# A change to a kernel

A Trainium2 kernel in Tile. Each change is traced through the code before it is run; then its result is given, and at the end why.

## The inputs

From the reference program:

~~~python
D_MODEL = 1024
BATCH = 1
SEQ = 1024
DEPTH = 2
CHUNK = 64
N_A_LAYERS = DEPTH // 2
N_B_LAYERS = DEPTH - N_A_LAYERS
A_HEADS = 8
A_HEAD_K = 128
A_HEAD_V = 128
A_QK_WIDTH = A_HEADS * A_HEAD_K
A_V_WIDTH = A_HEADS * A_HEAD_V
A_CONV = 4
A_CONV_WIDTH = 2 * A_QK_WIDTH + A_V_WIDTH
A_IN_WIDTH = 2 * A_QK_WIDTH + 2 * A_V_WIDTH + 2 * A_HEADS
B_HEADS = 16
B_HEAD_DIM = 64
B_WIDTH = B_HEADS * B_HEAD_DIM
LEFT_CHUNKS = 8
BAND = (LEFT_CHUNKS + 1) * CHUNK
REL_CLIP = 256
FFN_DIM = 2816
FFN_CONV = 3
EPS = 1e-6
NEG_INF = -1e30
kernel_name = "yoco_gdn_chunkattn_convffn"
_drawn_inputs = setup_inputs
def setup_inputs(seed: int = 0) -> dict:
    key = jax.random.key(seed)
    ks = jax.random.split(key, 22)
    def nrm(k, shape, scale):
        return jax.random.normal(k, shape, jnp.float32) * scale
    dt = jnp.exp(jax.random.uniform(ks[5], (N_A_LAYERS, A_HEADS), jnp.float32,
                                    minval=math.log(1e-3), maxval=math.log(1e-1)))
    return {
        "x": nrm(ks[0], (BATCH, SEQ, D_MODEL), 1.0),
        "a_norm": 1.0 + nrm(ks[1], (N_A_LAYERS, D_MODEL), 0.02),
        "a_w_in": nrm(ks[2], (N_A_LAYERS, D_MODEL, A_IN_WIDTH), D_MODEL ** -0.5),
        "a_conv": nrm(ks[3], (N_A_LAYERS, A_CONV, A_CONV_WIDTH), A_CONV ** -0.5),
        "a_A_log": jnp.log(jax.random.uniform(ks[4], (N_A_LAYERS, A_HEADS), jnp.float32, minval=1.0, maxval=16.0)),
        "a_dt_bias": dt + jnp.log(-jnp.expm1(-dt)),
        "a_out_norm": 1.0 + nrm(ks[6], (N_A_LAYERS, A_HEAD_V), 0.02),
        "a_w_out": nrm(ks[7], (N_A_LAYERS, A_V_WIDTH, D_MODEL), A_V_WIDTH ** -0.5),
        "kv_norm": 1.0 + nrm(ks[8], (D_MODEL,), 0.02),
        "w_kv": nrm(ks[9], (D_MODEL, 2 * B_WIDTH), D_MODEL ** -0.5),
        "b_norm": 1.0 + nrm(ks[10], (N_B_LAYERS, D_MODEL), 0.02),
        "b_w_q": nrm(ks[11], (N_B_LAYERS, D_MODEL, B_WIDTH), D_MODEL ** -0.5),
        "b_rel_bias": nrm(ks[12], (N_B_LAYERS, B_HEADS, 2 * REL_CLIP + 1), 0.1),
        "b_w_out": nrm(ks[13], (N_B_LAYERS, B_WIDTH, D_MODEL), B_WIDTH ** -0.5),
        "f_norm": 1.0 + nrm(ks[14], (DEPTH, D_MODEL), 0.02),
        "f_w_up": nrm(ks[15], (DEPTH, D_MODEL, 2 * FFN_DIM), D_MODEL ** -0.5),
        "f_conv": nrm(ks[16], (DEPTH, FFN_CONV, 2 * FFN_DIM), FFN_CONV ** -0.5),
        "f_conv_b": nrm(ks[17], (DEPTH, 2 * FFN_DIM), 0.01),
        "f_w_down": nrm(ks[18], (DEPTH, FFN_DIM, D_MODEL), FFN_DIM ** -0.5),
        "final_norm": 1.0 + nrm(ks[19], (D_MODEL,), 0.02),
    }
def setup_inputs(seed=0):
    import zlib
    import numpy as np
    out = dict(_drawn_inputs(seed))
    spreads = {}
    factors = {'a_out_norm': 4.458,
     'kv_norm': 8.0,
     'b_norm': 8.0,
     'b_rel_bias': 7.741,
     'f_norm': 2.961,
     'f_conv_b': 6.054,
     'final_norm': 2.838}
    for name, (base, spread) in spreads.items():
        noise = np.random.default_rng([zlib.crc32(name.encode()), seed]).standard_normal(out[name].shape)
        drawn = base * np.exp(spread * noise) if base else spread * noise
        out[name] = __import__('jax').numpy.asarray(drawn.astype(out[name].dtype))
    for name, factor in factors.items():
        out[name] = (out[name] * factor).astype(out[name].dtype)
    return out
~~~

## The kernel

This version passes the check below. Parts that the changes do not touch are left out, as marked.

~~~python
from collections import deque
from contextlib import ExitStack
import concourse.bass as bass
import concourse.tile as tile
from concourse import mybir
from concourse.masks import make_identity
from concourse._compat import with_exitstack
F32 = mybir.dt.float32
F32R = mybir.dt.float32r
I32 = mybir.dt.int32
AF = mybir.ActivationFunctionType
ALU = mybir.AluOpType
AX = mybir.AxisListType
P = 128
SEQ = 1024
KT = 8
HALF = 512
# ... lines 18 to 38 left out
):
    nc = tc.nc
    SB = dict(reuse_waits="tile")
    PS = dict(space=bass.MemoryType.PSUM, reuse_waits="tile")
    const = ctx.enter_context(tc.tile_pool(name="const", bufs=1))
    actp = ctx.enter_context(tc.tile_pool(name="actp", bufs=1))
    dram = ctx.enter_context(tc.tile_pool(name="dram", bufs=1, space=bass.MemoryType.DRAM))
# ... lines 46 to 57 left out
    g_kv = take(8)
    g_b = take(8)
# ... lines 60 to 63 left out
    ident = const.tile([P, P], F32, name="ident")
# ... lines 65 to 69 left out
    mm = nc.tensor.matmul
    def act_tiles(halves=(0, 1), into=None):
        xh, xl = into or ([[None, None] for _ in range(KT)], [[None, None] for _ in range(KT)])
        for k in range(KT):
            for s in halves:
                xh[k][s] = actp.tile([P, HALF], F32R, name=f"xh{k}_{s}", tag=f"xh{k}_{s}")
                xl[k][s] = actp.tile([P, HALF], F32R, name=f"xl{k}_{s}", tag=f"xl{k}_{s}")
        return xh, xl
    def split_w(raw, shape, fold=None, on_act=False):
# ... lines 79 to 87 left out
        hi = wp.tile(shape, F32R, name="whi", tag="whi")
        lo = wp.tile(shape, F32R, name="wlo", tag="wlo")
# ... lines 90 to 93 left out
    def load_w(src, c0, k0=0, nk=KT, w=P, fold=None, on_act=False):
        shape = [P, nk, w]
        raw = wp.tile(shape, F32, name="wraw", tag="wraw", bufs=2)
        nc.sync.dma_start(out=raw, in_=src[k0 * P : (k0 + nk) * P, c0 : c0 + w].rearrange("(k p) m -> p k m", p=P))
        return split_w(raw, shape, fold, on_act)
    def dense(ps, wt, wcol, rh, rl, ks, s, first=True, last=True):
        hi, lo = wt
        n = len(ks)
        for i, (kw, k) in enumerate(ks):
            st = first and i == 0
            sp = last and i == n - 1
            mm(ps, hi[:, kw, wcol : wcol + P], rh[k][s], start=st, stop=False)
            mm(ps, hi[:, kw, wcol : wcol + P], rl[k][s], start=False, stop=False)
            mm(ps, lo[:, kw, wcol : wcol + P], rh[k][s], start=False, stop=sp)
    def hs(s):
        return slice(s * HALF, (s + 1) * HALF)
    FULL = [(k, k) for k in range(KT)]
# ... lines 111 to 115 left out
        def mark(self, key):
            self.at[key] = self.now
# ... lines 118 to 179 left out
        def mark(self, key, t=None):
            super().mark(key)
            self.time[key] = self.T if t is None else t
        def when(self, *keys):
            return lambda: max([0.0, *(self.time[k] for k in keys)]) if all(k in self.time for k in keys) else None
        def add(self, rank, lock, cond, gen, ready=None):
            self.items.append([rank, lock, cond, gen, ready])
            self.items.sort(key=lambda it: it[0])
        def pe(self, n, dt=0.22):
            self.T += n * dt
        def on(self, e, cost, after=0.0):
            self.sums = getattr(self, "sums", {}); self.sums[e] = self.sums.get(e, 0) + cost + .05
            self.free[e] = max(self.free[e], self.T + 0.2, after if e != "G" else 0.0) + cost + 0.05
            return max(self.free[e], after + cost) + 0.1
        def later(self, t, f):
            if self.auto:
                f()
                return
            def go():
                f()
                return
                yield
            self.tick += 1
            self.add(0.5, ("later", self.tick), None, go(), t - self.slack)
        def bank(self):
            while self.aux[0][0] > self.T:
                yield min(self.aux[0][0], self.T + 1.0)
            self.aux.popleft()
            self.aux.append([1e9])
            return self.aux[-1]
# ... lines 210 to 281 left out
        wt = load()
        for s in range(2):
            ps = pacc.tile([P, HALF], F32, name="acc", tag="acc", bufs=3)
# ... lines 285 to 295 left out
    hp = wp = None
    def norm_steps(h, s, g, dst, keep=False, gap=False):
        run = env["run"](s) if "run" in env else None
        acc = run if run is not None else env["acc"](s)
        before = None
# ... lines 301 to 315 left out
        pss = env["aux"]("pss")
# ... lines 317 to 323 left out
        def low(t_, k):
            eng = (nc.gpsimd if k in (0, 1, 2, 3) else nc.vector) if keep and s == 1 else (nc.vector if k % 2 == 0 else nc.gpsimd)
            eng.tensor_tensor(dst[1][k][s], t_, dst[0][k][s].bitcast(F32), op=ALU.subtract)
# ... lines 327 to 329 left out
        before = None
# ... lines 331 to 342 left out
    wv = None
    def queue_out(w, h, n, soon, d_r, residual, early, start_need, late_need, g, alloc, begin, begin_need, both, delay):
        ks = FULL[:n]
# ... lines 346 to 406 left out
        tails = []
        acts, normed = [[[[None, None] for _ in range(KT)] for _ in range(2)] for _ in range(2)]
# ... lines 409 to 420 left out
    pacc = main_ps.enter_context(tc.tile_pool(name="pacc", bufs=3, **PS))
    pchain = main_ps.enter_context(tc.tile_pool(name="pchain", bufs=2, **PS))
    paux = main_ps.enter_context(tc.tile_pool(name="paux", bufs=2, **PS))
    pone = main_ps.enter_context(tc.tile_pool(name="pone", bufs=1, **PS))
    ctx_h = ExitStack()
    d_r0 = {(c, s, u): dram.tile([P, SEQ], F32, name=f"d_r0{c}{s}{u}") for c in range(2) for s in range(2) for u in range(2)}
    d_r1 = dram.tile([SEQ, SEQ], F32, name="d_r1")
# ... lines 428 to 432 left out
    with ExitStack() as ph:
        wp = ph.enter_context(tc.tile_pool(name="wp0", bufs=2, **SB))
        dp = ph.enter_context(tc.tile_pool(name="dp", bufs=1, **SB))
# ... lines 436 to 440 left out
        even, odd, upper = (dp.tile([P, 1], F32, name=n) for n in ("even", "odd", "upper"))
# ... lines 442 to 445 left out
        dq = early_dp.enter_context(tc.tile_pool(name="dq", bufs=1, side="right", **SB))
# ... lines 447 to 469 left out
        tiles = [0, 0]
        def units(s, wt, post):
            ps = pacc.tile([P, HALF], F32, name="acc", tag="acc", bufs=3)
# ... lines 473 to 483 left out
            raw = wp.tile([P, KT, P], F32, name="wraw", tag="wraw", bufs=2)
# ... lines 485 to 508 left out
        def project(m, dsts, key, store=None, n_from=0):
# ... lines 510 to 627 left out
            at = dp.tile([P, 4, P], F32, name="at", tag="at", bufs=4)
# ... lines 629 to 661 left out
            pv = paux.tile([P, HALF], F32, name="pv", tag="pa")
# ... lines 663 to 701 left out
        def merge(t, j):
            b = [slice(32 * i, 32 * i + 32) for i in range(4)]
            D = dq.tile([P, 8, 32], F32, name="D", tag="D", bufs=1)
# ... lines 705 to 712 left out
            T = dq.tile([P, 8, 32], F32, name="T", tag="T", bufs=1)
            X = dq.tile([P, 8, 32], F32, name="X", tag="X", bufs=1)
# ... lines 715 to 884 left out
        def turn_last(k, s, vv):
            yield from wait(("gate", k), ("acts", s))
# ... lines 887 to 896 left out
        def yz(k, s):
            yield from wait(("turned", k, s), ("z", k, s))
# ... lines 899 to 908 left out
            yield from wait(("acts", s))
# ... lines 910 to 917 left out
            (nc.vector if e == "D" else nc.gpsimd).tensor_tensor(acts[1][k][s], yt, acts[0][k][s].bitcast(F32), op=ALU.subtract)
            wv.mark(("act", k, s), wv.on(e, 0.95 if e == "D" else 1.35, t))
        def gate_z(hd):
            def post(s, ps):
                zt = dp.tile([P, HALF], F32, name="zt", tag="zt", bufs=3)
                nc.scalar.copy(zt, ps)
                nc.sync.dma_start(out=d_z[hd][s], in_=zt)
                wv.mark(("z", hd, s), wv.on("A", 0.6) + 4.15)
# ... lines 926 to 944 left out
        def turn_x(s, k0=0):
# ... lines 946 to 1030 left out
                ps = pacc.tile([P, HALF], F32, name="acc", tag="acc", bufs=3)
# ... lines 1032 to 1086 left out
            hp = ctx_h.enter_context(tc.tile_pool(name="hp", bufs=1, side="right", **SB))
# ... lines 1088 to 1097 left out
        def there(*keys):
            need = wv.when(*keys)
            return lambda: need() is not None and need() <= wv.T
        its = {}
        U16 = mybir.dt.uint16
        d_xt = dram.tile([2 * SEQ, SEQ], U16, name="d_xt")
        def turn_halves(b):
            st = dp.tile([P, SEQ], U16, name="xm", tag="xm", bufs=2)
            nc.sync.dma_start(out=st, in_=x.bitcast(U16)[:, b * P : (b + 1) * P], transpose=True)
            yield wv.T + 6.0
            nc.sync.dma_start(out=d_xt[b * P : (b + 1) * P], in_=st)
            yield wv.T + 6.0
        def out_tile(m, s):
            shape = [P, KT, P]
            raw = wp.tile(shape, F32, name="wraw", tag="wraw", bufs=2)
# ... lines 1113 to 1148 left out
        ORDER = [(w[0], int(w[1])) for w in "k2 k0 k1 k3 q2 q0 q1 k5 k4 q3 v0 v1 k6 v2 v3 k7 q4 q5 q6 q7 v5 v4 v6 v7".split()]
        wv = Flow()
        wv.brief, wv.early = True, 5
        wv.slack = 0.5
        wv.far = 4.0
# ... lines 1154 to 1163 left out
        xh, xl = act_tiles()
        with tc.manual_schedule(engines={mybir.EngineType.PE, mybir.EngineType.DVE, mybir.EngineType.Activation}):
            begin_input()
        with tc.manual_schedule(engines={mybir.EngineType.PE}):
            wv.fetch(0)
            wv.fetch(2)
        wv.auto = False
        with tc.manual_schedule(engines={mybir.EngineType.PE, mybir.EngineType.DVE, mybir.EngineType.Activation}):
            tails = []
            acts, normed = [[[[None, None] for _ in range(KT)] for _ in range(2)] for _ in range(2)]
            for b in range(16):
                wv.add(2, ("turned x", b % 2), wv.when(("out", 0, 0)), turn_halves(b))
            for t in range(4):
# ... lines 1177 to 1183 left out
                for j in range(2):
                    free = [("chain", t - 1, j)] if t > 0 else []
# ... lines 1186 to 1191 left out
            wv.add(0, "begin", wv.when(*[(w, hd, 1) for w in ("prep", "merged") for hd in range(4, 8)]), begin())
            wv.add(0, "room", wv.when(*[("out", hd, 1) for hd in range(4)], *[("in", hd) for hd in range(8)]), make_room())
            for n, (k, s) in enumerate([(k, 0) for k in range(8)] + [(k, 1) for k in range(4)]):
                wv.add(1.5 if s == 0 else 3, ("yz", n % 6), wv.when(*[("gram", hd, 1) for hd in range(4, 8)]), yz(k, s))
            for k in range(4, 8):
                wv.add(3, ("gate", k % 2), wv.when(("z", k, 1), *[("act", e, 0) for e in range(8)]), gate(k, 1))
            for s in range(2):
                for m in range(KT):
                    wv.dense.append((lambda: True, there("begun", *[("act", k, s) for k in range(KT)]), out_tile(m, s)))
# ... lines 1201 to 1219 stand in the diff
        tt = lambda eng, o, a, b, op: eng.tensor_tensor(o, a, b, op=op)
        d_c = d_r if layer == 0 else {(c, s, u): dram.tile([P, SEQ], F32, name=f"d_c{c}{s}{u}") for c in range(2) for s in range(2) for u in range(2)}
        d_e = [dram.tile([P, SEQ], F32, name=f"d_e{layer}_{u}") for u in range(2)]
        left, right = ExitStack(), ExitStack()
        tp = left.enter_context(tc.tile_pool(name=f"ft{layer}", bufs=1, **SB))
        wf = right.enter_context(tc.tile_pool(name=f"fw{layer}", bufs=1, side="right", **SB))
        wd = right.enter_context(tc.tile_pool(name=f"fd{layer}", bufs=1, side="right", **SB))
        ctx_x = ExitStack()
        xt = ctx_x.enter_context(tc.tile_pool(name=f"xt{layer}", bufs=1, **SB))
        NG = 9
        RINGS = dict(u=3, d=2, e=2)
        H = {'cut': ({(0, 1): (0, 0), (1, 0): (1, 0), (1, 1): (1, 1)}, {(0, 1): (0, 0), (1, 0): (0, 0), (1, 1): (1, 0)}), 'c0': ({(0, 0): 'gg', (0, 1): 'av', (1, 0): 'av', (1, 1): 'ag'}, {(0, 0): 'gg', (0, 1): 'gg', (1, 0): 'gg', (1, 1): 'ag'}), 'x': {('s', 7): (5, 1), ('h', 7): (6, 1.306), ('s', 6): (5, 1.466), ('h', 6): (6, 2.01), ('l', 7): (7, 2.004), ('l', 6): (7, 2.612), ('s', 5): (9, 2), ('h', 5): (9, 2.01), ('l', 5): (10, 2.406), ('s', 4): (11, 2), ('h', 4): (11, 2.918), ('l', 4): (12, 1.039)}, 'xl': {7: (), 6: (), 5: (), 4: ()}, 'beats': ({(0, 2): 1, (1, 0): 20}, {(1, 3): 1, (2, 0): 20}), 'first': [(1, 1), (1, 2), (2, 1), (1, 7), (2, 2), (1, 6), (1, 5), (2, 7), (1, 4), (1, 3), (2, 6), (2, 5), (2, 4), (2, 3), (3, 1)], 'o': (2, 3, 5, 7, 7, 9, 11), 'ops': {(3, 3): (0.5, 2.5, 'v'), (3, 4): (1, 2, 'v'), (3, 2): (0.5, 1.12, 'v'), (1, 3): (1.1, 3, 'v'), (2, 7): (1, 3, 'g'), (2, 6): (1.1, 2.5, 'g'), (1, 5): (1, 1.3, 'v'), (3, 7): (0.5, 1.7, 'v'), (2, 1): (0.5, 2.5, 'v'), (3, 5): (1, 3, 'g'), (3, 6): (1.1, 1.12, 'g')}, 'conv': {0: {'g0': (11, 3.208), 'v0': (12, 1.815), 'v1': (13, 2), 'v2': (14, 2.418), 'g1': (14, 0.401), 'g2': (15, 2.01), 's': (16, 0.011), 'm': (17, 2)}, 1: {'v0': (18, 1.304), 'v1': (18, 1.468), 'v2': (19, 2), 'g0': (19, 0.403), 'g1': (20, 0.913), 'g2': (21, 0.903), 's': (22, 1.6), 'm': (23, 1.311)}, 2: {'v0': (22, 1.164), 'v1': (25, 1.805), 'v2': (25, 2), 'g0': (24, 2.606), 'g1': (26, 0.906), 'g2': (27, 0.408), 's': (28, 1.6), 'm': (30, 1.805)}}, 'gp': {1: (18, 1.807), 2: (24, 1.602)}, 'mix': (0, 1)}
        seq, jobs = [], {}
        def at(i, f, rank=1):
            jobs.setdefault(max(i, 0), []).append((rank, f))
        def cut_high(src, ring, copy=nc.scalar.copy):
            hi, lo = [(wd if ring == "e" else wf).tile([P, HALF], F32R, name=ring + x, tag=ring + x, bufs=RINGS[ring]) for x in "hl"]
# ... lines 1237 to 1240 left out
        def cut(src, ring, copy=nc.scalar.copy):
            hi, lo = cut_high(src, ring, copy)
# ... lines 1243 to 1248 left out
        kc = [slice(k * P, (k + 1) * P) for k in range(4)]
        lo4, hi4 = range(4), range(4, 8)
        own = lambda ks, s: [(xs[0][k][s], xs[1][k][s]) for k in ks]
        more = lambda n: [tuple(xt.tile([P, HALF], F32R, name=f"x{n}{i}{k}", tag=f"x{n}{i}{k}") for i in "hl") for k in range(4)]
        X = {1: own(lo4, 0), 2: own(hi4, 0)}
        b = lambda k, s: h[k][:, hs(s)]
        def sums(n):
            for k in range(4):
                if n == 7:
                    tt(nc.vector, b(k, 1), b(4 + k, 1), b(k, 1), sub)
                elif n == 6:
                    tt(nc.vector, b(k, 0), b(k, 1), b(k, 0), add)
                elif n == 5:
                    tt(nc.vector, b(4 + k, 1), b(4 + k, 1), b(k, 0), sub)
                else:
                    tt(nc.vector, b(4 + k, 0), b(4 + k, 0), b(k, 0), sub)
        place = {7: lambda k: b(k, 1), 6: lambda k: b(k, 0), 5: lambda k: b(4 + k, 1), 4: lambda k: b(4 + k, 0)}
        def highs(n):
            if n == 7:
                X[7] = [tuple(actp.tile([P, HALF], F32R, name=f"x7{i}{k}", tag=f"x{i}{k}_1") for i in "hl") for k in range(4)]
            for k in range(4):
                nc.scalar.copy(X[n][k][0], place[n](k))
        def lows(n):
            for k in range(4):
                tt(nc.gpsimd if k in H["xl"][n] else nc.vector, X[n][k][1], place[n](k), X[n][k][0].bitcast(F32), sub)
        raw, ops = {}, {}
# ... lines 1275 to 1277 left out
        def load(j, q, t_=None):
            t_ = t_ or room(j, q)
            k0, m = 4 * (q % 10 - 1), j if q < 20 else FP + j
            nc.sync.dma_start(out=t_, in_=w_up[k0 * P : (k0 + 4) * P, m * P : (m + 1) * P].rearrange("(k p) m -> p k m", p=P))
            raw[j, q] = t_.rearrange("p k m -> p (k m)")
# ... lines 1283 to 1296 left out
        def operand(j, n, lo=True):
            a = lambda q: raw[j, q]
            left_sum(j, n)
            src = a({1: 11, 2: 12, 7: 21, 6: 21, 5: 11, 4: 22, 3: 12}[n])
            ops[j, n] = cut_high(src, "e" if (j, n) in H["first"][: H["mix"][layer]] else "u")
            if lo:
                cut_low(src, *ops[j, n], nc.gpsimd)
            return lambda eng: cut_low(src, *ops[j, n], eng)
        pre, conv_t, hid, keep, bank = {}, {}, {}, {}, {}
# ... lines 1306 to 1309 left out
        def taps(j, v, step, c0=0, c1=SEQ):
# ... lines 1311 to 1322 left out
        def silu(j, c0=0, c1=SEQ):
            nc.scalar.activation(conv_t[j, 0][:, c0:c1], conv_t[j, 0][:, c0:c1], AF.Silu)
        def gated(j, c0=0, c1=SEQ):
            tt(nc.vector, conv_t[j, 1][:, c0:c1], conv_t[j, 1][:, c0:c1], conv_t[j, 0][:, c0:c1], ALU.mult)
        def hidden(j, c0=0, c1=SEQ):
            if j not in hid:
                if j == FP - 1:
                    hid[j] = [fin.tile([P, SEQ], F32R, name=f"hid{i}", tag=f"hid{i}") for i in "hl"]
                else:
                    room_ = {18: (5, 6), 19: (7, 2), 20: (3, 4)}[j]
                    hid[j] = [hp.tile([P, SEQ], F32R, name=f"hid{i}", tag=f"h{layer + 1}_{n}") for n, i in zip(room_, "hl")]
# ... lines 1334 to 1336 left out
        def product(j, n):
            o = {2: 1, 4: 7, 3: 5}.get(n, n)
            if n == 1 and j < 3:
                bank[j, n] = pacc.tile([P, SEQ], F32, name="pu1", tag="d", bufs=2)[:, 0:HALF]
            elif o == n:
                bank[j, n] = pacc.tile([P, HALF], F32, name=f"pu{n}", tag="u", bufs=4)
            for k in range(4):
                triple(bank[j, o], ops[j, n], X[n][k], kc[k], o == n and k == 0, k == 3)
# ... lines 1345 to 1347 left out
                keep[j] = tp.tile([P, HALF], F32, name="keep", tag="keep", bufs=2)
# ... lines 1349 to 1351 left out
                keep[j, 7] = tp.tile([P, HALF], F32, name="keep7", tag="keep7")
# ... lines 1353 to 1372 left out
                keep[v] = tp.tile([P, HALF], F32, name="keep", tag="keep", bufs=2)
# ... lines 1374 to 1378 left out
        pos = {}
        ORDER = 1, 2, 5, 3, 6, 7, 4
        def step(key, f):
            pos[key] = len(seq)
            seq.append(f)
        ops0 = {}
        first_ps = {}
        for _ in range(2):
            pacc.tile([P, SEQ], F32, name="pu1", tag="d", bufs=2)
        def plain(i):
            def f():
                s, r, c = ((0, 0, 0), (0, 0, 1), (0, 1, 0), (0, 1, 1), (1, 0, 0), (1, 1, 0), (1, 0, 1), (1, 1, 1))[i]
                if c == 0:
                    first_ps[s, r] = pacc.tile([P, HALF], F32, name="pu0", tag="u", bufs=4)
                if i == 4:
                    X[3] = own(hi4, 1)
                x_ = own((lo4, hi4)[c], s)
                for k in range(4):
                    triple(first_ps[s, r], ops0[r, c], x_[k], kc[k], c == 0 and k == 0, c == 1 and k == 3)
                    for _ in range(H["beats"][layer].get((i, k), 0)):
                        next(tail, None)
            return f
# ... lines 1401 to 1403 left out
        first = H["first"]
        plan = first + [(j, n) for j in range(3, FP - 1) for n in (1, 7, 6, 5, 2, 4, 3) if (j, n) != (3, 1)]
# ... lines 1406 to 1422 left out
        end, fin_at = pc[7], pos["d", NG - 1, 4]
# ... lines 1424 to 1436 left out
        j_ = FP - 1
# ... lines 1438 to 1447 left out
        for q, t_ in zip((21, 22), late):
# ... lines 1449 to 1454 left out
        for (r, c), (i, rank) in H["cut"][layer].items():
# ... lines 1456 to 1458 left out
        X[6], X[5], X[4] = more("t2"), more("t1"), more("t4")
# ... lines 1460 to 1467 left out
        when = {
            j: [(i, (dict(v0=v0, v1=v1, v2=v2, g0=g0, g1=g1, g2=g2, s=silu, m=gated)[f],), r) for f, (i, r) in H["conv"][j].items()]
            for j in range(3)
        }
# ... lines 1472 to 1490 left out
            fin = right.enter_context(tc.tile_pool(name=f"fin{layer}", bufs=1, side="right", **SB))
# ... lines 1492 to 1561 left out
        for g in range(NG):
# ... lines 1563 to 1566 left out
            for n in ORDER:
# ... lines 1568 to 1575 left out
                at(p_[n] + 1, lambda g=g, n=n: drain(g, n), 0)
# ... lines 1577 to 1599 left out
        def cut_last(q):
            k, s = slots[q]
            hi, lo = [actp.tile([P, HALF], F32R, name=f"f{x}{q}", tag=f"x{x}{k}_{s}") for x in "hl"]
# ... lines 1603 to 1609 left out
        if layer == 0:
            def part(s, m, ks):
                def f():
                    if ks[0] == 0:
# ... lines 1614 to 1617 left out
                        else:
                            fps[s, m] = pacc.tile([P, HALF], F32, name="pf", tag="u", bufs=4)
                    for k in ks:
                        triple(fps[s, m], fw[m], [t_[:, hs(s)] for t_ in hid[k0 + k]], kc[k], k == 0, k == 3)
                        if (s, m, k) in ((1,5,3),(1,6,2)):
                            next(norms[0])
                return f
            def closing(s, m):
                def f():
# ... lines 1627 to 1633 stand in the diff
                            next(norms[0], None)
                return f
            for m in range(KT):
                step(("f", 0, m, 0), part(0, m, range(3)))
            for m in range(KT):
                step(("f", 0, m), part(0, m, range(3, 4)))
            for m in range(KT):
                step(("f", 1, m), part(1, m, range(4)))
# ... lines 1642 to 1644 left out
            def fin_h():
                for m in range(KT):
                    fh[m] = fin.tile([P, SEQ], F32, name=f"h{m}", tag=f"h{m}")
# ... lines 1648 to 1650 left out
                rooms = [x for _ in range(3) for x in ("uh", "ul")]
                def tmp():
                    rooms.append(rooms.pop(0))
                    return wf.tile([P, HALF], F32, name="nt", tag=rooms[-1], bufs=3)
                env["tmp"] = tmp
                env["acc"] = lambda s: wf.tile([P, HALF], F32, name="nacc", tag="dh", bufs=2)
                env["aux"] = lambda name: pacc.tile([P, SEQ], F32, name=name, tag="d", bufs=2)
            at(end, fin_h, 3)
        else:
            def load_t(t):
                fh[t] = fin.tile([P, SEQ], F32, name=f"ht{t}", tag=f"ht{t}")
# ... lines 1662 to 1765 left out
                        at(i + 5, lambda t=t, c=c, q=q: send_r(t, c, q), 3.9)
                        i += 5
        with tc.manual_schedule():
            for i in range(len(seq) + 8):
                for _, f in sorted(jobs.pop(i, ()), key=lambda j_: j_[0]):
                    f()
                if i < len(seq):
# ... lines 1773 to 1796 stand in the diff
    with ExitStack() as ph:
        odd = ctx_o.enter_context(tc.tile_pool(name="bp1", bufs=1, **SB))
        bp = ph.enter_context(tc.tile_pool(name="bp", bufs=1, **SB))
        for _ in range(3):
            bp.tile([P, HALF], F32, name="vt", tag="vt", bufs=3)
        early_bp = ExitStack()
        even = early_bp.enter_context(tc.tile_pool(name="bp0", bufs=1, side="right", **SB))
        kvs = {}
        lows = {}
        def q_low(i):
            if i not in lows:
                lows[i] = [(odd if i else even).tile([P, SEQ], F32R, name=f"qL{a}", tag=f"qL{a}", bufs=1) for a in range(2)]
                for a in range(2):
                    nc.gpsimd.memset(lows[i][a][64 - 64 * a : 128 - 64 * a].bitcast(F32), 0.0)
            return lows[i]
        wv = Flow()
# ... lines 1813 to 1828 stand in the diff
                for i in range(KT):
                    dense(ps, wt, 0, xh, xl, FULL[i : i + 1], s, first=i == 0, last=i == KT - 1)
                    if i < KT - 1:
# ... lines 1832 to 1839 stand in the diff
            def post_k(s, ps):
                if s == 0:
                    kv["k"] = [(odd if p % 2 else even).tile([P, SEQ], F32R, name="kA", tag="kA", bufs=2) for _ in range(2)]
                c, kA = hs(s), kv["k"]
                for a, (r, r2) in enumerate(own):
                    nc.scalar.copy(kA[a][r, c], ps[r])
                def low():
                    for a, (r, r2) in enumerate(own):
                        nc.vector.tensor_tensor(kA[a][r2, c], ps[r], kA[a][r, c].bitcast(F32), op=ALU.subtract)
                    wv.on("D", 1.56)
                wv.later(wv.on("A", 1.38), low)
            def post_q(s, ps):
                if s == 0:
                    kv["q"] = [(odd if p % 2 else even).tile([P, SEQ], F32R, name="qA", tag="qA", bufs=2) for _ in range(2)]
                    kv["ql"] = q_low(p % 2)
                c, qA, qL = hs(s), kv["q"], kv["ql"]
                for a, (r, r2) in enumerate(own):
                    nc.scalar.activation(qA[a][r, c], ps[r], AF.Copy, scale=0.125)
                def low():
                    for a, (r, r2) in enumerate(own):
                        nc.vector.scalar_tensor_tensor(qL[a][r, c], ps[r], 0.125, qA[a][r, c].bitcast(F32), op0=ALU.mult, op1=ALU.subtract)
                    for a, (r, r2) in enumerate(own):
                        nc.vector.tensor_copy(qA[a][r2, c], qA[a][r, c].bitcast(F32))
# ... lines 1863 to 1889 stand in the diff
                vs = [kv["v"][a][:, 4 * s : 4 * s + 4, :] for a in range(2)]
                vf = bp.tile([P, 4, P], F32, name="vf", tag="vf", bufs=1)
                m = vf.rearrange("p b c -> p (b c)").bitcast(U16).rearrange("p (c h) -> p c h", h=2)
                for i in range(2):
                    nc.scalar.copy(m[:, :, i], st[:, i].rearrange("p b c -> p (b c)"))
                yield max(wv.on("A", 1.44), 0) - wv.slack
                for a in range(2):
                    nc.scalar.copy(vs[a][:, :, 0:64], vf[:, :, 64 * a : 64 * a + 64])
                def low():
                    for a in range(2):
# ... lines 1900 to 1932 stand in the diff
        def bias_tile(hd):
            b = bp.tile([P, 640], F32, name="bt", tag="bt", bufs=3)
            src = bass.AP(b_bias.tensor, b_bias.offset + hd * 767, [[1, P], [1, 640]])
            nc.sync.dma_start(out=b, in_=src)
            nc.gpsimd.memset(b[0:64, 0:64], NEG)
            nc.gpsimd.memset(b[64:128, 576:640], NEG)
# ... lines 1939 to 1951 left out
        def score(u, kv, a, t, bt):
# ... lines 1953 to 1957 left out
            k0 = (t - nk + 1) * P
# ... lines 1959 to 1981 left out
        def score_run():
            for p, a, tp in units:
                yield from wait(("kq", p))
# ... lines 1985 to 2000 left out
        def turn_run():
            for p, a, tp in units:
                yield from wait(("sc", p, a, tp), *[("S", p, a, tp, i) for i in range(2)])
# ... lines 2004 to 2033 left out
                    def low(v=v, one=one, slot=slot, n=len(some)):
                        for s_, h_, l_ in v:
                            nc.vector.tensor_tensor(l_, s_, h_.bitcast(F32), op=ALU.subtract)
                        one[0] = slot[0] = wv.on("D", 0.08 * len(v) + 0.135 * n)
                    wv.later(t0, low)
                    yield
        def apply_run():
            left = sum(1 for _ in units)
            po = None
            while left:
# ... lines 2044 to 2048 left out
                if b0 == 0:
                    yield from wait(*[("v", p, s) for s in range(1 + tp // 2)])
# ... lines 2051 to 2066 left out
                    def add(po=po, tm=tm, p=p, a=a, tp=tp):
                        oT = oTs[p]
                        nc.vector.tensor_tensor(oT[64 * a : 64 * a + 64, tp * 256 : tp * 256 + 256], po[64:128, 0:256], tm, op=ALU.add)
                        po_free[0] = t = wv.on("D", 0.86)
                        close(p, a, tp, oT, t)
# ... lines 2072 to 2094 left out
        def early_o(k, s):
# ... lines 2096 to 2098 left out
            yield from wait(("acts", s))
# ... lines 2100 to 2115 left out
        NO = 6
# ... lines 2117 to 2182 left out
            def split(raw):
                hi = wp.tile(shape, F32R, name="whi", tag="whi")
                lo = wp.tile(shape, F32R, name="wlo", tag="wlo")
                nc.scalar.copy(hi, raw)
                for c in range(w_ // P):
                    nc.gpsimd.tensor_tensor(lo[:, :, kc(c)], raw[:, :, kc(c)], hi[:, :, kc(c)].bitcast(F32), op=ALU.subtract)
                wv.on("G", 1.89, wv.on("A", 0.80))
                wts.append((hi, lo))
# ... lines 2191 to 2203 left out
                def then(s=s, m=m):
                    nc.scalar.dma_start(out=d_r1[m * P : (m + 1) * P, hs(s)], in_=h[m][:, hs(s)])
                    if m == 0:
                        its[s] = norm_steps(h, s, g_f[:, 1], normed, keep=True, gap=s == 0)
                    next(its[s])
                    wv.on("D", 0.29, wv.on("A", 0.80))
                    if m == KT - 1:
                        if s == 1:
                            tails.append(its[s])
                        else:
                            wv.add(1.5, "normed", lambda t0=wv.T: t0 + 1.5, tail(its[s]))
# ... lines 2215 to 2254 left out
    def norm_out(t, ht, fin):
# ... lines 2256 to 2259 left out
        def go():
# ... lines 2261 to 2281 left out
                return
            nc.scalar.activation(jk, ht, AF.Square, accum_out=ss[:, 0:1])
            eps = epst
            nc.scalar.activation(ss[:, 1:2], ss[:, 0:1], AF.Sqrt, scale=1.0 / SEQ, bias=eps)
            yield
            nc.vector.reciprocal(ss[:, 1:2], ss[:, 1:2])
            for i in range(2):
# ... lines 2289 to 2295 stand in the diff
    import numpy as np
    def colv(a, n):
        return np.asarray(a).reshape(n, P).T
    c = [
        np.asarray(i["a_conv"])[0].reshape(4, 24, P).transpose(2, 1, 0).reshape(P, -1),
        np.asarray(i["f_conv"]).reshape(2, 3, 44, P).transpose(3, 0, 2, 1).reshape(P, -1),
        np.asarray(i["f_conv_b"]).reshape(2, 44, P).transpose(2, 0, 1).reshape(P, -1),
# ... lines 2303 to 2343 left out
~~~

## The check

Each version is built for the chip and then run in the instruction-level simulator with its race detector on. The run must end, and the outputs must be finite and agree with the reference within bounds. A version can fail by a data race, a semaphore race, a deadlock, NaN or inf, wrong values, a read of memory that it has not written, or a refusal by the build. The simulator fills memory that was never written with NaN and refuses most reads of bytes that still belong to an earlier tile. Tile gives a tile its slot at its first write; tiles of one tag take their slots in the order in which the code first writes them, while other ready work may be reordered; a deadlock over slots is found when the kernel is built. The race detector takes semaphore waits and drains, with what follows from them, as order. Queue order serves between TensorE's matmuls and transposes, except in the row-tile case below; on another engine it does not order a compute instruction's write after an earlier compute instruction's read, whatever the distance. It also counts as data races, when nothing orders them, two engines on one PSUM bank and 32-partition quadrant, reads included; two matmuls from different row tiles of one tiling mode into one bank and quadrant; and two Pool instructions in which different Q7 cores both read or both write the same 16 partitions, the cores being counted from each operand's start partition. A wait on an engine's compute instruction covers its earlier compute instructions. Most reads of SBUF or PSUM bytes last written under another tensor's name are refused, padding included.

## Change 1, to the kernel above

~~~diff
--- before.py
+++ after.py
@@ -1201,19 +1201,150 @@
             wv.run(lambda: not (wv.dense or wv.items or wv.late or wv.cur or wv.nxt))
             env["cut"] = 1
             del env["run"]
-    def two_tiles(wts, tail, then):
-        pss = [[pacc.tile([P, HALF], F32, name="acc", tag="u", bufs=4) for _ in range(2)] for _ in wts]
-        for s in range(2):
-            for n, (ps, wt) in enumerate(zip(pss, wts)):
-                for i in range(KT):
-                    dense(ps[s], wt, 0, xh, xl, FULL[i : i + 1], s, first=i == 0, last=i == KT - 1)
-                    if (n, i) in ((0, 6), (1, 3)):
-                        next(tail, None)
-                if (s, n) == (1, 0):
-                    then()
-            for _ in tail:
-                pass
-            yield pss
+    def first_halves(wts, tail):
+        pss = [pacc.tile([P, HALF], F32, name="acc", tag="u", bufs=4) for _ in wts]
+        for n, (ps, wt) in enumerate(zip(pss, wts)):
+            for i in range(KT):
+                dense(ps, wt, 0, xh, xl, FULL[i : i + 1], 0, first=i == 0, last=i == KT - 1)
+                if (n, i) in ((0, 6), (1, 3)):
+                    next(tail, None)
+        for _ in tail:
+            pass
+        return pss
+    def values(wts, pss, raw, load, fh, fin, wf, wd, d_vt, more):
+        sub, add = ALU.subtract, ALU.add
+        tt = lambda eng, o, a, b, op: eng.tensor_tensor(o, a, b, op=op)
+        seq, jobs, pos = [], {}, {}
+        def at(i, f, rank=1):
+            jobs.setdefault(max(i, 0), []).append((rank, f))
+        def step(key, f):
+            pos[key] = len(seq)
+            seq.append(f)
+        kc = [slice(k * P, (k + 1) * P) for k in range(4)]
+        b = lambda k, s: fh[k][:, hs(s)]
+        place = {7: lambda k: b(k, 1), 6: lambda k: b(k, 0), 5: lambda k: b(4 + k, 1), 4: lambda k: b(4 + k, 0)}
+        own = lambda ks, s: [(xh[k][s], xl[k][s]) for k in ks]
+        X = {1: own(range(4), 0), 2: own(range(4, 8), 0), 3: own(range(4, 8), 1)}
+        def new_x(n):
+            pool, tag = (fin, "h0 h1 h2 h3") if n == 5 else (hp, "h1_4 h1_5 h1_6 h1_7" if n == 6 else "h1_0 h1_1 h1_2 h1_3")
+            t_ = [pool.tile([P, SEQ], F32R, name=f"xsum{n}", tag=x) for x in tag.split()]
+            X[n] = [(t_[k // 2][:, hs(k % 2)], t_[2 + k // 2][:, hs(k % 2)]) for k in range(4)]
+        def sums(n):
+            for k in range(4):
+                if n == 7:
+                    tt(nc.vector, b(k, 1), b(4 + k, 1), b(k, 1), sub)
+                elif n == 6:
+                    tt(nc.vector, b(k, 0), b(k, 1), b(k, 0), add)
+                else:
+                    tt(nc.vector, place[n](k), place[n](k), b(k, 0), sub)
+        def highs(n):
+            new_x(n)
+            for k in range(4):
+                nc.scalar.copy(X[n][k][0], place[n](k))
+        def lows(n, k):
+            tt(nc.gpsimd if k % 2 else nc.vector, X[n][k][1], place[n](k), X[n][k][0].bitcast(F32), sub)
+        def fold(j, q):
+            k0 = 4 * (q % 10 - 1)
+            g = g_kv[:, k0 : k0 + 4].rearrange("p (k o) -> p k o", o=1).broadcast_to([P, 4, P])
+            t_ = raw[j, q].rearrange("p (k m) -> p k m", k=4)
+            tt(nc.gpsimd, t_, t_, g, ALU.mult)
+        ops, bank = {}, {}
+        def left_sum(j, n):
+            a = lambda q: raw[j, q]
+            if n == 7:
+                tt(nc.vector, a(21), a(11), a(21), sub)
+            elif n == 6:
+                tt(nc.vector, a(21), a(22), a(21), sub)
+            elif n == 5:
+                tt(nc.vector, a(11), a(21), a(11), add)
+            elif n == 3:
+                tt(nc.vector, a(12), a(12), a(21), sub)
+        def operand(j, n):
+            left_sum(j, n)
+            src = raw[j, {1: 11, 2: 12, 7: 21, 6: 21, 5: 11, 4: 22, 3: 12}[n]]
+            hi, lo = ops[j, n] = [wf.tile([P, HALF], F32R, name="u" + x, tag="u" + x, bufs=3) for x in "hl"]
+            nc.scalar.copy(hi, src)
+            tt(nc.gpsimd, lo, src, hi.bitcast(F32), sub)
+        def product(j, n):
+            o = {2: 1, 4: 7, 3: 5}.get(n, n)
+            if n == 7:
+                if j != 2:
+                    sevens.append(pacc.tile([P, SEQ], F32, name="pv7", tag="d", bufs=2))
+                bank[j, n] = sevens[-1][:, hs(int(j == 2))]
+            elif o == n:
+                bank[j, n] = pacc.tile([P, HALF], F32, name=f"pv{n}", tag="u", bufs=4)
+            (wh, wl), ps = ops[j, n], bank[j, o]
+            for k in range(4):
+                x_ = X[n][k]
+                mm(ps, wh[:, kc[k]], x_[0], start=o == n and k == 0, stop=False, skip_group_check=True)
+                mm(ps, wh[:, kc[k]], x_[1], start=False, stop=False, skip_group_check=True)
+                mm(ps, wl[:, kc[k]], x_[0], start=False, stop=k == 3, skip_group_check=True)
+        sevens = []
+        hid = [fin.tile([P, SEQ], F32, name=f"keep{x}", tag=f"hid{x}") for x in "hl"]
+        keep = {1: hid[0][:, hs(0)], 2: hid[0][:, hs(1)], 3: hid[1][:, hs(0)], (1, 7): hid[1][:, hs(1)]}
+        turn = [0]
+        def out(tile_, s, src):
+            turn[0] ^= 1
+            vt = wf.tile([P, 2, 4, P], mybir.dt.uint16, name="vt", tag=("dh", "dl")[turn[0]], bufs=2)
+            nc.scalar.copy(vt.rearrange("p h b t -> p h (b t)"), src.bitcast(mybir.dt.uint16).rearrange("p (t h) -> p h t", h=2))
+            nc.sync.dma_start(out=d_vt[2 * tile_ + s].rearrange("(h b c) t -> c h b t", h=2, b=4), in_=vt)
+        def added(tile_, s, p_, k_):
+            t_ = wd.tile([P, HALF], F32, name="vsum", tag="el", bufs=2)
+            tt(nc.vector, t_, p_, k_, add)
+            out(tile_, s, t_)
+        def after(j, n):
+            p_ = bank[j, {2: 1, 4: 7, 3: 5}.get(n, n)]
+            if n == 1:
+                nc.scalar.copy(keep[j], p_)
+            elif n == 2:
+                out(2 * j, 0, p_)
+            elif n == 6:
+                tt(nc.vector, keep[j], p_, keep[j], add)
+                if j > 1:
+                    keep[j, 7] = wd.tile([P, HALF], F32, name="keep7", tag="eh", bufs=2)
+                tt(nc.vector, keep[j, 7], bank[j, 7], keep[j], add)
+            elif n == 5:
+                added(2 * j + 1, 1, p_, keep[j, 7])
+            elif n == 4:
+                added(2 * j + 1, 0, p_, keep[j])
+            elif n == 3:
+                added(2 * j, 1, p_, keep[j])
+        seconds = []
+        def plain(n, i):
+            def f():
+                if i == 0:
+                    seconds.append(pacc.tile([P, HALF], F32, name="acc", tag="u", bufs=4))
+                dense(seconds[n], wts[n], 0, xh, xl, FULL[4 * i : 4 * i + 4], 1, first=i == 0, last=i == 1)
+            return f
+        for n in range(2):
+            for i in range(2):
+                step(("v", n, i), plain(n, i))
+            at(pos["v", n, 1] + 1, lambda n=n: out(n, 1, seconds[n]), 0)
+        plan = [(1, 1), (2, 1), (1, 2), (3, 1), (2, 2), (3, 2)] + [(j, n) for n in (7, 6) for j in range(1, 4)] + [(1, 5), (2, 5), (1, 3), (3, 5), (2, 3), (3, 3)] + [(j, 4) for j in range(1, 4)]
+        for j, n in plan:
+            step((j, n), lambda j=j, n=n: product(j, n))
+            at(pos[j, n] - 2, lambda j=j, n=n: operand(j, n), 1)
+            at(pos[j, n] + 1, lambda j=j, n=n: after(j, n), 0)
+        for n in range(2):
+            at(0, lambda n=n: out(n, 0, pss[n]), -1)
+        for f, n, i in ((sums, 7, 0), (highs, 7, 0), (sums, 6, 1), (highs, 6, 2), (sums, 5, 3), (sums, 4, 4), (highs, 5, 9), (highs, 4, 13)):
+            at(i, lambda f=f, n=n: f(n), 2)
+        for n, i in ((7, 3), (6, 6), (5, 10), (4, 14)):
+            for k in range(4):
+                at(i + k // 2, lambda n=n, k=k: lows(n, k), 2.5)
+        for j, i in ((1, -1), (2, 2), (3, 4)):
+            for q, d in ((11, 0), (12, 1), (21, 4), (22, 5)):
+                at(i + d, lambda j=j, q=q: fold(j, q), 0.5)
+        end = len(seq)
+        for f, i, r in more(end):
+            at(i, f, r)
+        with tc.manual_schedule():
+            for i in range(end + 2):
+                for _, f in sorted(jobs.pop(i, ()), key=lambda j_: j_[0]):
+                    f()
+                if i < end:
+                    seq[i]()
+        assert not jobs
     def ffn(layer, h, hp, xs, tail, d_r, last):
         w_up, w_dn = f_w_up[layer], f_w_down[layer]
         sub, add = ALU.subtract, ALU.add
@@ -1627,7 +1758,7 @@
                     tt(nc.vector, fh[m][:, hs(s)], fps[s, m], fh[m][:, hs(s)], add)
                     nc.sync.dma_start(out=d_h[m][:, hs(s)], in_=fh[m][:, hs(s)])
                     if m == 0:
-                        norms.append(norm_steps(fh, s, None, last))
+                        norms.append(norm_steps(fh, s, None, last, keep=True))
                     next(norms[s])
                     if s == 1 and m > 5:
                         for _ in range((2, 8)[m - 6]):
@@ -1773,24 +1904,56 @@
                     seq[i]()
         assert not jobs
         left.close()
-        return right, norms[1] if norms else None
+        return right, norms[1] if norms else None, (fh, fin, wf, wd)
     main_ps.close()
     main_ps = ctx.enter_context(ExitStack())
     pacc = main_ps.enter_context(tc.tile_pool(name="pacc1", bufs=1, **PS))
     env["aux"] = lambda name: pacc.tile([P, SEQ], F32, name=name, tag="d", bufs=2)
     d_h = [dram.tile([P, SEQ], F32, name=f"d_h{k}") for k in range(KT)]
     xb = ([[None, None] for _ in range(KT)], [[None, None] for _ in range(KT)])
-    ctx_f, tail0 = ffn(0, h, hp, normed, tails[0], d_r0, xb)
+    ctx_f, tail0, (fh, fin, wf, wd) = ffn(0, h, hp, normed, tails[0], d_r0, xb)
     ctx_o = ctx.enter_context(ExitStack())
     wp = ctx_o.enter_context(tc.tile_pool(name="wp1", bufs=2, **SB))
     xh, xl = xb
+    U16 = mybir.dt.uint16
+    d_vt = [dram.tile([2 * HALF, P], U16, name=f"d_vt{i}") for i in range(16)]
+    v_raw = {}
+    def load_v(j, q):
+        pool, tag, bufs = ((wf, f"r{q}", 1 if q == 12 else 2), (wd, "ay", 1) if q == 12 else (wf, f"r{q}", 2), (wd, f"a{q}", 1))[j - 1]
+        t_ = pool.tile([P, 4, P], F32, name=f"v{q}", tag=tag, bufs=bufs)
+        k0, m = 4 * (q % 10 - 1), 2 * j + (q > 20)
+        nc.sync.dma_start(out=t_, in_=w_kv[k0 * P : (k0 + 4) * P, 1024 + m * P : 1024 + (m + 1) * P].rearrange("(k p) m -> p k m", p=P))
+        v_raw[j, q] = t_.rearrange("p k m -> p (k m)")
+    def first_kq(end):
+        made = []
+        def load(src):
+            made.append([wp.tile([P, KT, P], F32, name="wraw", tag="wraw", bufs=2)])
+            nc.sync.dma_start(out=made[-1][0], in_=src[:, 0:P].rearrange("(k p) m -> p k m", p=P))
+        def fold(n, k):
+            raw = made[n][0]
+            nc.scalar.activation(raw[:, k], raw[:, k], AF.Copy, scale=(g_kv, g_b)[n][:, k : k + 1])
+        def high(n):
+            made[n] += [wp.tile([P, KT, P], F32R, name="w" + x, tag="w" + x) for x in ("hi", "lo")]
+            nc.scalar.copy(made[n][1], made[n][0])
+            ready.append(made[n][1:])
+        def low(n, c):
+            raw, hi, lo = made[n]
+            c = slice(2 * c, 2 * c + 2)
+            nc.gpsimd.tensor_tensor(lo[:, c], raw[:, c], hi[:, c].bitcast(F32), op=ALU.subtract)
+        for n in range(2):
+            yield lambda n=n: load((w_kv, b_w_q)[n]), 6 + n, 3
+            for k in range(KT):
+                yield lambda n=n, k=k: fold(n, k), 11 + 5 * n + k // 2, 2
+            yield lambda n=n: high(n), 15 + 5 * n, 2
+            for c in range(4):
+                yield lambda n=n, c=c: low(n, c), 15 + 5 * n + c, 2.5
     ready = []
-    def next_tile():
-        raw = wp.tile([P, KT, P], F32, name="wraw", tag="wraw", bufs=2)
-        nc.sync.dma_start(out=raw, in_=w_kv[:, 1024 : 1024 + P].rearrange("(k p) m -> p k m", p=P))
-        ready.append(split_w(raw, [P, KT, P], fold=g_kv))
-    first = two_tiles([load_w(w_kv, 0, fold=g_kv, on_act=True), load_w(b_w_q, 0, fold=g_b, on_act=True)], tail0, next_tile)
-    next(first)
+    v_wts = [load_w(w_kv, 1024 + n * P, fold=g_kv, on_act=True) for n in range(2)]
+    for j in range(1, 4):
+        for q in (11, 12, 21, 22):
+            load_v(j, q)
+    v_pss = first_halves(v_wts, tail0)
+    values(v_wts, v_pss, v_raw, load_v, fh, fin, wf, wd, d_vt, first_kq)
     ctx_f.close()
     ctx_h.close()
     d_o = [dram.tile([P, SEQ], F32, name=f"d_o{k}") for k in range(KT)]
@@ -1813,16 +1976,12 @@
         wv.slack = 0.22
         wv.far = 5.79
         def kv_tile(src, c0, g, post):
-            if ready:
-                wt = ready.pop()
-                yield
-            else:
-                shape = [P, KT, P]
-                raw = wp.tile(shape, F32, name="wraw", tag="wraw", bufs=2)
-                nc.sync.dma_start(out=raw, in_=src[:, c0 : c0 + P].rearrange("(k p) m -> p k m", p=P))
-                yield
-                wt = split_w(raw, shape, fold=g)
-                wv.on("G", 3.61, wv.on("A", 0.89, wv.on("G", 2.6)))
+            shape = [P, KT, P]
+            raw = wp.tile(shape, F32, name="wraw", tag="wraw", bufs=2)
+            nc.sync.dma_start(out=raw, in_=src[:, c0 : c0 + P].rearrange("(k p) m -> p k m", p=P))
+            yield
+            wt = split_w(raw, shape, fold=g)
+            wv.on("G", 3.61, wv.on("A", 0.89, wv.on("G", 2.6)))
             yield
             for s in range(2):
                 ps = pacc.tile([P, HALF], F32, name="acc", tag="acc", bufs=3)
@@ -1832,8 +1991,6 @@
                         yield
                 post(s, ps)
                 yield
-        U16 = mybir.dt.uint16
-        d_vt = [dram.tile([2 * HALF, P], U16, name=f"d_vt{i}") for i in range(4)]
         def queue_kv(p):
             own = [(slice(64 * a, 64 * a + 64), slice(64 - 64 * a, 128 - 64 * a)) for a in range(2)]
             kv = kvs[p] = {}
@@ -1863,27 +2020,14 @@
                     t = wv.on("D", 3.30)
                     if s == 1:
                         wv.mark(("kq", p), t)
+                    if p == 7:
+                        act_tiles((s,), acts)
+                        wv.mark(("acts", s))
                 wv.later(wv.on("A", 0.30), low)
-            def turn(s, vt):
-                slot = yield from wv.bank()
-                pv = pB.tile([P, 4, P], F32, name="pvt", tag="pt", bufs=2)
-                for t in range(4):
-                    nc.tensor.transpose(pv[:, t], vt[:, t * P : (t + 1) * P], ident)
-                wv.pe(4, 0.02)
-                views = [(kv["v"][a][:, 4 * s : 4 * s + 4, :], pv[:, :, 64 * a : 64 * a + 64]) for a in range(2)]
-                for vs, src in views:
-                    nc.scalar.copy(vs[:, :, 0:64], src)
-                slot[0] = 1e9
-                def low():
-                    for vs, src in views:
-                        nc.vector.tensor_tensor(vs[:, :, 64:128], src, vs[:, :, 0:64].bitcast(F32), op=ALU.subtract)
-                    slot[0] = t = wv.on("D", 0.48)
-                    wv.mark(("v", p, s), t)
-                wv.later(wv.on("A", 0.64), low)
-            def turn_halves(s, vt):
-                d = d_vt[(2 * p + s) % 4]
-                nc.sync.dma_start(out=d.rearrange("(h b c) t -> c h b t", h=2, b=4), in_=vt)
-                yield wv.T + 5.57
+            def turn_halves(s):
+                if s == 0:
+                    kv["v"] = [(odd if p % 2 else even).tile([P, 8, P], F32R, name="V", tag="V", bufs=2) for _ in range(2)]
+                d = d_vt[2 * p + s]
                 st = bp.tile([P, 2, 4, P], U16, name="vu", tag="vu", bufs=1)
                 nc.sync.dma_start(out=st.rearrange("p h b c -> p (h b c)"), in_=d, transpose=True)
                 yield wv.T + 6.0
@@ -1900,33 +2044,19 @@
                         nc.vector.tensor_tensor(vs[a][:, :, 64:128], vf[:, :, 64 * a : 64 * a + 64], vs[a][:, :, 0:64].bitcast(F32), op=ALU.subtract)
                     wv.mark(("v", p, s), wv.on("D", 0.61))
                 wv.later(wv.on("A", 0.46), low)
-            def post_v(s, ps):
-                if s == 0:
-                    kv["v"] = [(odd if p % 2 else even).tile([P, 8, P], F32R, name="V", tag="V", bufs=2) for _ in range(2)]
-                if p >= 1:
-                    vt = bp.tile([P, 2, 4, P], U16, name="vt", tag="vt", bufs=3)
-                    nc.scalar.copy(vt.rearrange("p h b t -> p h (b t)"), ps.bitcast(U16).rearrange("p (t h) -> p h t", h=2))
-                    wv.add(1, ("turn", 0), lambda t0=wv.on("A", 1.1): t0, turn_halves(s, vt))
-                    if p == 7:
-                        act_tiles((s,), acts)
-                        wv.mark(("acts", s))
-                    return
-                vt = bp.tile([P, HALF], F32, name="vt", tag="vt", bufs=3)
-                nc.scalar.copy(vt, ps)
-                t0 = wv.on("A", 0.68)
-                wv.add(1.5, "turn", lambda: t0 - wv.slack, turn(s, vt))
-                if p == 7:
-                    act_tiles((s,), acts)
-                    wv.mark(("acts", s))
+            for s in range(2):
+                wv.add(1, ("turn", 0), wv.when(*([("o", p - 2)] if p > 1 else [])), turn_halves(s))
             if p == 0:
-                pss = next(first)
-                for post, ps in zip((post_k, post_q), pss):
-                    for s in range(2):
-                        post(s, ps[s])
-            for n, (src, c0, g, post) in enumerate(((w_kv, p * P, g_kv, post_k), (b_w_q, p * P, g_b, post_q), (w_kv, 1024 + p * P, g_kv, post_v))):
-                if p > 0 or n == 2:
-                    free = [] if p < 2 else [(("scored", "o")[n == 2], p - 2)]
-                    wv.dense.append((lambda: True, there(*free), kv_tile(src, c0, g, post)))
+                wts = ready[:]
+                for s in range(2):
+                    for post, wt in zip((post_k, post_q), wts):
+                        ps = pacc.tile([P, HALF], F32, name="acc", tag="u", bufs=4)
+                        dense(ps, wt, 0, xh, xl, FULL, s)
+                        post(s, ps)
+                return
+            for src, g, post in ((w_kv, g_kv, post_k), (b_w_q, g_b, post_q)):
+                free = [] if p < 2 else [("scored", p - 2)]
+                wv.dense.append((lambda: True, there(*free), kv_tile(src, p * P, g, post)))
         def there(*keys):
             need = wv.when(*keys)
             return lambda: need() is not None and need() <= wv.T
@@ -2289,7 +2419,7 @@
                 nc.vector.scalar_tensor_tensor(ht[:, hs(i)], ht[:, hs(i)], ss[:, 1:2], g_fin[0][:, hs(i)], op0=ALU.mult, op1=ALU.mult)
                 nc.sync.dma_start(out=out[t * P : (t + 1) * P, hs(i)], in_=ht[:, hs(i)])
         return go()
-    ctx_f, _ = ffn(1, h, hp, normed, tails[0], d_r1, norm_out)
+    ctx_f, _, _ = ffn(1, h, hp, normed, tails[0], d_r1, norm_out)
     ctx_f.close()
     ctx_h.close()
 def _lay(i):
~~~

### Trace

1. Diff, hunk by hunk.
 - `two_tiles` becomes `first_halves` (PSUM tag `u`) and `values`, a seven-product scheme for V tiles 2 to 7. `values` uses PSUM tags `u` and `d`, wf tags `uh/ul/dh/dl`, wd tags `eh/el`, fin tags `h0..h3`/`hidh/hidl`, and hp tags `h1_0..h1_7`.
 - `norm_steps` in `closing` gains `keep=True`. `ffn` returns `(fh, fin, wf, wd)`.
 - `d_vt` grows to 16 DRAM tiles. `load_v` fills `v_raw`. `first_kq` prepares the first K and Q weights into `ready`.
 - `kv_tile` loses its `ready` branch. `turn` and `post_v` go, and `turn_halves` now reads `d_vt[2 * p + s]` alone.
 - At `p == 0`, `queue_kv` runs `dense` into tag `u`. The last `ffn` call unpacks three values.

2. PSUM slots of tag `u` (4 of one bank each). `first_halves` takes slots 0 and 1, and `seconds` takes 2 and 3. The plan starts at step 4: (1,1)=4, (2,1)=5, (1,2)=6, (3,1)=7, (2,2)=8, (3,2)=9, 7s at 10 to 12, 6s at 13 to 15, (1,5)=16, (2,5)=17, (1,3)=18, (3,5)=19, (2,3)=20, (3,3)=21, 4s at 22 to 24; end is 25.
 - `out(n, 0, pss[n])` is emitted at 0, and `out(n, 1, seconds[n])` at 2 and 4. pv1 for j=1 (step 4) takes slot 0, j=2 slot 1, j=3 (step 7) slot 2.
 - pv6 j=1 (13) takes slot 3. j=2 (14) takes slot 0, read by `after(1,2)` at 7. j=3 takes slot 1.
 - pv5 j=1 (16) takes slot 2, whose last reader is `after(3,2)` at 10. The later ones wait on readers at 15 and 16. Each reader is emitted before the write that reuses its slot, so no cycle forms.
 - Tag `d`: two tiles of two banks. j=1 and j=2 share one, in different banks; j=3 takes the second. The total is 8 banks, which fits.

3. Weight ring `uh/ul`, bufs 3: `operand` is emitted at pos-2. At step 8 the operand for position 10 is written while those for 8 and 9 are live, and position 7's product has been emitted. Three slots suffice.

4. Are the folds before their uses? For j=1, 11 and 12 fold at 0, 21 at 3 and 22 at 4; the first operands come at 2 and 4, (1,7) at 8. For j=3, 11 folds at 4 and is used at 5; 12 folds at 5 and is used at 7; 21 folds at 8 and is used at 10; 22 folds at 9, with first use (3,6) at 13. All in time. The last job is `after(3,4)` at 25, inside `range(end + 2)`, so `assert not jobs` holds on the printed keys; `first_kq` reaches 23.

5. Activation buffers. X7 and X4 share `h1_0..h1_3`: X7 is last read by product (3,7) at 12 and X4 is written from 13. X5 is written at 9 into `h0..h3`, the room of `fh[0..3]`. Those are last read by `sums(4)` at 4 and `lows(6)` at 6 and 7, while `highs(5)` reads `fh[4..7]`. That closes. Who put the normalised rows into `fh` lies in left-out lines of `norm_steps` under `keep`.

6. The right operands, with B11=(0..3, s0), B21=(4..7, s0), B12=(0..3, s1), B22=(4..7, s1).
 - `sums(7)`: B22-B12 = T3. `sums(6)`: T3+B11 = T2.
 - `sums(5)`: B22-T2 = B12-B11 = T1. `sums(4)`: B21-T2 = -T4.
 In-place reuse is safe: `sums(6)` reads T3 without changing it, and `lows(7)` at 3 and 4 reads that place.

7. The left operands. `load_v` gives 11 and 12 as output tile 2j with k halves 0 and 1, and 21 and 22 as tile 2j+1. `tt(eng, o, a, b, op)` yields a op b, as `lows` confirms (value minus its high part).
 - n=7: `tt(nc.vector, a(21), a(11), a(21), sub)` gives A11-A21 = S3.
 - n=6: `tt(nc.vector, a(21), a(21), a(22), sub)` gives S3-A22 = A11-A21-A22.
 - n=5: `a(11) = a(21) + a(11)`. n=3: `a(12) = a(12) - a(21)`.
 Does n=6 carry the sign that the sums need? Winograd's S2 is A21+A22-A11, so the buffer holds -S2.

8. Test against the outputs, for j=1.
 - `after(j,6)` sets keep = P1 + p6, with p6 = (-S2)·T2. The needed U2 is P1 + S2·T2. Could the later steps absorb the sign?
 - C11: P1+P2 in bank 1, correct.
 - Product 5 uses A11-S2 = 2A11-A21-A22 where S1 = A21+A22 is needed. Product 3 uses A12+S2 where A12-S2 is needed.
 - C21 = bank 7 + keep = S3T3 - A22T4 + P1 - S2T2.
 Take scalars: A11=1, the other A zero; B11=1, the other B zero. S3=1, the buffer after n=6 is 1, T3=0, T2=1, T1=-1, X4=-1.
 P1=1, p6=1, keep=2, keep7=2. Product 4 is 0·(-1)=0, so C21=0+2=2. The true C21 is A21B11+A22B21=0.
 With S2=-1 the buffer would give keep=0 and C21=0. The sign is not absorbed.

9. Check the remaining outputs of the same example: the n=5 operand is 1+1=2, p5=2·(-1)=-2, C22=keep7-2=0, which is right here only by chance. Product 3's operand is 0-1=-1 against B22=0, so C12=-2+2=0. With A22=1 and B11=1 alone: S3=0, buffer -1, T2=1, p6=-1, keep=-1, and C21=keep+A22·(B21-T2)=-1-1=-2 where 0 is true. In general two of the four blocks of V tiles 2 to 7 differ by terms as large as the values themselves.

10. Other places. `vt` at 2·4·128 two-byte items is 2 KiB, the size of a [P,512] fp32 tile. `turn_halves` reads `d_vt[2 * p + s]`, written by `out(tile_, s, …)` with the same index and rearrangement. ScalarE reads PSUM as 16-bit at element-aligned starts, which the Trainium skill's PSUM page permits. GpSimd operands (`fold`, `operand` low, `lows`) are all SBUF. The pool behind `pacc` at the `p == 0` use of tag `u` is `pacc1`.

11. Ranking. The slots, rings, folds and index bounds close on the printed lines. The operand order in `left_sum` at n=6 is certain on every schedule and yields finite numbers: attention heads fed by V tiles 2 to 7 use wrong values, far outside rounding. The forecast is a run that ends and disagrees with the reference.

Verdict before the run: it gives wrong values (chance of passing: 4 in 100).

### Result

The version passed the check. It also gave the right result on a Trainium2 chip.

## Why change 1 passed

A near version deadlocked:

~~~text
DeadlockException: Deadlock detected!
Tile uh_13692 (needed by I-13694, InstTensorCopy from kernel.py::1264) is waiting for a slot of tag 'uh' (without tag= or offset=, a tile's tag is its name) of pool 'fw0' (bufs=3); all of that tag's slots are held by uh_13617, uh_13641, uh_13665.
If the tiles on a line above must be live at the same time, raise bufs= for their tag or give some of them another tag.
  line 2462, in kernel: with _tile.TileContext(nc) as tc:
~~~

From that version to this one (the hunks that bear on the fault; 6 others are left out):

~~~diff
--- before.py
+++ after.py
@@ -1313,16 +1321,16 @@
                 step(("v", n, i), plain(n, i))
             at(pos["v", n, 1] + 1, lambda n=n: out(n, 1, seconds[n]), 0)
-        plan = [(1, 1), (2, 1), (1, 2), (3, 1), (2, 2), (3, 2)] + [(j, n) for j in range(1, 4) for n in (7, 6, 5, 4, 3)]
+        plan = [(1, 1), (2, 1), (1, 2), (3, 1), (2, 2), (3, 2)] + [(j, n) for n in (7, 6) for j in range(1, 4)] + [(1, 5), (2, 5), (1, 3), (3, 5), (2, 3), (3, 3)] + [(j, 4) for j in range(1, 4)]
         for j, n in plan:
             step((j, n), lambda j=j, n=n: product(j, n))
-            at(pos[j, n] - 3, lambda j=j, n=n: operand(j, n), 1)
+            at(pos[j, n] - 2, lambda j=j, n=n: operand(j, n), 1)
             at(pos[j, n] + 1, lambda j=j, n=n: after(j, n), 0)
         for n in range(2):
             at(0, lambda n=n: out(n, 0, pss[n]), -1)
-        for i, (f, n) in enumerate(((sums, 7), (highs, 7), (sums, 6), (highs, 6), (sums, 5), (highs, 5), (sums, 4), (highs, 4))):
-            at(i + i // 2, lambda f=f, n=n: f(n), 2)
-        for i, n in enumerate((7, 6, 5, 4)):
+        for f, n, i in ((sums, 7, 0), (highs, 7, 0), (sums, 6, 1), (highs, 6, 2), (sums, 5, 3), (sums, 4, 4), (highs, 5, 9), (highs, 4, 13)):
+            at(i, lambda f=f, n=n: f(n), 2)
+        for n, i in ((7, 3), (6, 6), (5, 10), (4, 14)):
             for k in range(4):
-                at((5, 8, 10, 12)[i] + k // 2, lambda n=n, k=k: lows(n, k), 2.5)
+                at(i + k // 2, lambda n=n, k=k: lows(n, k), 2.5)
         for j, i in ((1, -1), (2, 2), (3, 4)):
             for q, d in ((11, 0), (12, 1), (21, 4), (22, 5)):
~~~

The narrowest place is the weight ring: `operand` takes `"u" + x` tiles with `bufs=3`, and under `manual_schedule` each trip emits its jobs before `seq[i]`. A tile frees its slot only after the product that reads it.

With `at(pos[j, n] - 2, …)`, trip i first writes the operand of position i+2. The operands of i and i+1 are still unread, since product i follows in the same trip. Three tiles live, three slots.

The near version had `pos[j, n] - 3`. The plan starts at position 4, so operands for 4, 5 and 6 are written at trips 1, 2 and 3. At trip 4 the operand for 7 needs a fourth slot before product 4 has been emitted; TensorE can still run product 4, but at trip 13 product 13 needs `lows(4, 3)`, which stands on GpSimd behind the low part of the waiting operand for 16. The message fits: `uh_13692` waits for tag `uh` (bufs=3), all held by `uh_13617, uh_13641, uh_13665`. The waiting `InstTensorCopy` is `nc.scalar.copy(hi, src)`. The message names no positions. The deciding rule: on an engine that `manual_schedule` orders (here, without `engines=`, every engine) an instruction that waits for a slot holds up everything written after it on its engine, so the order deadlocks when the reader that would free the slot needs work held up behind the waiting write or behind an instruction that depends on it.

The arithmetic also holds: `tt(nc.vector, a(21), a(22), a(21), sub)` gives A22-S3 = A21+A22-A11 = S2, from which S1 = A11+S2 and A12-S2 follow. The near version's deadlock gave no program. The version itself also ran right on the chip.

The trace in hindsight. Step 7 went wrong. It quotes `tt(nc.vector, a(21), a(21), a(22), sub)`, but the printed line under `n == 6` is `tt(nc.vector, a(21), a(22), a(21), sub)`. The operands were swapped in copying, and the sign was then taken as established.

With the printed order, A22-S3 is S2 itself. In step 8's example (A11=1, B11=1) the buffer is -1, p6=-1, keep=0 and C21=0, as required. In step 9's second example (A22=1, B11=1) the buffer is 1, keep=1 and C21=1-1=0. Steps 8, 9 and 11 rest on the misquote, so the claimed fault does not exist; the passing version does not have it.

Step 3 did count the real risk rightly: three live operands, three slots. One slip in step 2: the later pv5 slots wait on `after` at 14 and 15, not 15 and 16, which changes nothing.

To carry over. When operands are prepared some steps ahead in a manually ordered loop, count the live tiles at the write, including the one whose reader is emitted later in the same trip, against `bufs`. Before calling a sign fault in an in-place sum, compare the quoted operand order with the printed line.
